# A change to a kernel

A Trainium2 kernel in raw Bass. Each change is traced through the code before it is run; then its result is given, and at the end why.

## The inputs

From the reference program:

~~~python
D_MODEL = 1024
BATCH = 1
SEQ = 1024
DEPTH = 2
GRID_W = 64
CTX_LEN = 256
HEAD_DIM = 64
BLOCK = 128
WINDOW = 128
ATTN_SCALE = HEAD_DIM ** -0.5
ROPE_THETA = 10000.0
AXIS_FREQS = HEAD_DIM // 4
A_HEADS = 4
A_KV_HEADS = 2
B_HEADS = 4
B_KV_HEADS = 2
C_HEADS = 8
C_HEAD_DIM = 64
C_INNER = C_HEADS * C_HEAD_DIM
C_GROUPS = 2
C_STATE = 128
C_CONV = 5
C_CHUNK = 128
C_CONV_CH = C_INNER + 2 * C_GROUPS * C_STATE
MIX_WIDTH = (A_HEADS + B_HEADS) * HEAD_DIM + C_INNER
PROJ_SIZES = (A_HEADS * HEAD_DIM, A_KV_HEADS * HEAD_DIM, A_KV_HEADS * HEAD_DIM,
              B_HEADS * HEAD_DIM, B_KV_HEADS * HEAD_DIM, B_KV_HEADS * HEAD_DIM,
              C_INNER, C_CONV_CH, 2 * C_HEADS)
IN_COLS = sum(PROJ_SIZES)
D_FF = -(-8 * D_MODEL // (3 * 256)) * 256
DEEPNORM_ALPHA = (2 * DEPTH) ** 0.25
DEEPNORM_BETA = (8 * DEPTH) ** -0.25
LN_EPS = 1e-5
RMS_EPS = 1e-6
F32 = jnp.float32
kernel_name = 'hybrid_hymba_dit_prefix_block'
_drawn_inputs = setup_inputs
def setup_inputs(seed: int = 0) -> dict:
    key = jax.random.key(seed)
    ks = jax.random.split(key, 23)
    nrm = lambda k, shape, scale: jax.random.normal(k, shape, F32) * scale
    dt0 = jnp.exp(jax.random.uniform(ks[13], (DEPTH, 2, C_HEADS), F32, math.log(1e-3), math.log(1e-1)))
    return {
        'x': nrm(ks[0], (BATCH, SEQ, D_MODEL), 1.0),
        'c': nrm(ks[1], (BATCH, D_MODEL), 1.0),
        'ctx': nrm(ks[2], (BATCH, CTX_LEN, D_MODEL), 1.0),
        'c_ctx': nrm(ks[3], (D_MODEL,), 1.0),
        'w_ada': nrm(ks[4], (DEPTH, D_MODEL, 6 * D_MODEL), 0.5 * D_MODEL ** -0.5),
        'b_ada': nrm(ks[5], (DEPTH, 6 * D_MODEL), 0.01),
        'w_in': nrm(ks[6], (DEPTH, D_MODEL, IN_COLS), D_MODEL ** -0.5),
        'sink': nrm(ks[7], (DEPTH, A_HEADS), 0.5),
        'q_gain': 1.0 + nrm(ks[8], (DEPTH, HEAD_DIM), 0.02),
        'k_gain': 1.0 + nrm(ks[9], (DEPTH, HEAD_DIM), 0.02),
        'conv_w': nrm(ks[10], (DEPTH, C_CONV, C_CONV_CH), C_CONV ** -0.5),
        'conv_b': nrm(ks[11], (DEPTH, C_CONV_CH), 0.01),
        'a_log': jnp.log(jax.random.uniform(ks[12], (DEPTH, 2, C_HEADS), F32, 1.0, 16.0)),
        'dt_bias': dt0 + jnp.log(-jnp.expm1(-dt0)),
        'd_skip': 1.0 + nrm(ks[14], (DEPTH, C_HEADS), 0.02),
        'gnorm_w': 1.0 + nrm(ks[15], (DEPTH, C_INNER), 0.02),
        'w_out': nrm(ks[16], (DEPTH, MIX_WIDTH, D_MODEL), DEEPNORM_BETA * MIX_WIDTH ** -0.5),
        'ln1_g': 1.0 + nrm(ks[17], (DEPTH, D_MODEL), 0.02),
        'ln1_b': nrm(ks[18], (DEPTH, D_MODEL), 0.01),
        'ln2_g': 1.0 + nrm(ks[19], (DEPTH, D_MODEL), 0.02),
        'ln2_b': nrm(ks[20], (DEPTH, D_MODEL), 0.01),
        'w_gu': nrm(ks[21], (DEPTH, D_MODEL, 2 * D_FF), D_MODEL ** -0.5),
        'w_down': nrm(ks[22], (DEPTH, D_FF, D_MODEL), DEEPNORM_BETA * D_FF ** -0.5),
    }
def setup_inputs(seed=0):
    import zlib
    import numpy as np
    out = dict(_drawn_inputs(seed))
    spreads = {}
    factors = {'ctx': 8.0,
     'c_ctx': 4.588,
     'b_ada': 8.0,
     'sink': 64.0,
     'q_gain': 8.0,
     'k_gain': 8.0,
     'conv_b': 8.0,
     'd_skip': 35.859,
     'gnorm_w': 30.076,
     'ln1_b': 4.07,
     'ln2_b': 4.028}
    for name, (base, spread) in spreads.items():
        noise = np.random.default_rng([zlib.crc32(name.encode()), seed]).standard_normal(out[name].shape)
        drawn = base * np.exp(spread * noise) if base else spread * noise
        out[name] = __import__('jax').numpy.asarray(drawn.astype(out[name].dtype))
    for name, factor in factors.items():
        out[name] = (out[name] * factor).astype(out[name].dtype)
    return out
~~~

## The kernel

This version passes the check below. Parts that the changes do not touch are left out, as marked.

~~~python
from contextlib import ExitStack
import numpy as np
import concourse.bass as bass
from concourse import mybir
ALU = mybir.AluOpType
ACT = mybir.ActivationFunctionType
AX = mybir.AxisListType
F32 = mybir.dt.float32
F32R = mybir.dt.float32r
P = 128
D = 1024
SEQ = 1024
# ... lines 13 to 16 left out
HD = 64
HEADS = 4
CH = 8
GROUPS = 2
CONV = 5
D_FF = 2816
KT = D // P
TT = TOK // P
# ... lines 25 to 31 left out
CHUNKS = ((0, 512), (512, 512), (SEQ, CTX))
ORDER = (2, 0, 1)
IDENT, UPTO, FROM, AFTER, BEFORE, ONES, MEAN, BLOCK64, ROT, MASKS = (P * j for j in range(10))
# ... lines 35 to 41 left out
DTB = SINK + HEADS
# ... lines 43 to 59 left out
    first, second = (r // quarter) % 2 == 0, (r // quarter) % 2 == 1
# ... lines 61 to 81 left out
        at = self.at
# ... lines 83 to 102 left out
        self.mixab = at("mix_ab", [P, 4, TT, P], F32, kb=90)
        self.mixc = at("mix_c", [P, TT, 512], F32, kb=150)
# ... lines 105 to 107 left out
    def at(self, name, shape, dtype, kb=None, low=None):
        off = self.base + low if kb is None else self.top + int(kb * 1024)
        return self.nc.alloc_sbuf_tensor_at(name, shape, dtype, offset=off)
    def sem(self, name):
        self.stage_sems.append(self.nc.alloc_semaphore(name))
        return self.stage_sems[-1]
# ... lines 114 to 117 left out
    def c(self, col, n=P):
        return self.const[:, col:col + n]
    def bank(self, b, n=512):
        return self.ps[:, 512 * b:512 * b + n]
# ... lines 122 to 127 left out
        self.tiles_in, self.ada = tiles_in, ada
# ... lines 129 to 131 left out
def raw(t):
    return t.bitcast(F32)
def three_pass(pe, out, w_hi, w_lo, h_hi, h_lo, first, last):
    pe.matmul(out, w_hi, h_hi, start=first, stop=False)
    pe.matmul(out, w_hi, h_lo, start=False, stop=False)
    return pe.matmul(out, w_lo, h_hi, start=False, stop=last)
# ... lines 138 to 159 left out
    def __init__(self, pl, l, first, end, scale_tiles, conditions=2, product_kb=144):
        self.conditions = conditions
        self.pl, self.l, self.first, self.end, self.scale_tiles = pl, l, first, end, scale_tiles
# ... lines 163 to 173 left out
        pl, a = self.pl, self.pl.a
# ... lines 175 to 177 left out
    def load(self, sp, r):
        n = self.SLOTS
        for s in range(n):
            sp.wait_ge(self.tile_done, r * n + (s + 1))
            sp.dma_start(self.w[s][:, :], self.pl.a["w_ada"][self.l, r * n + (s + self.first)]) \
                .then_inc(self.w_in[s], 16)
# ... lines 184 to 186 left out
    def sums(self, dve, r):
        n = self.SLOTS
        for s in range(n):
            dve.wait_ge(self.w_in[s], r * 16 + 16)
            dve.wait_ge(self.tile_done, r * n + (s + n))
            tile = r * n + (s + self.first)
            for c in range(self.conditions):
                done = self.tile_done if c == self.conditions - 1 else self.first_done
                dve.scalar_tensor_tensor(out=self.product[:, :], in0=self.w[s][:, :], scalar=1.0,
                                         in1=self.cond[:, c, :], op0=ALU.mult, op1=ALU.mult,
                                         accum_out=self.pl.mod[:, tile, c:c + 1]).then_inc(done, 1)
                if c < self.conditions - 1:
                    dve.wait_ge(done, r * n + (s + 1))
    def finish(self, dve, begin=None):
        pl, begin = self.pl, self.first if begin is None else begin
# ... lines 202 to 205 left out
        bias = pl.bada[:, begin:self.end].unsqueeze(2).broadcast_to([P, count, 2])
# ... lines 207 to 225 left out
    ada = Modulation(pl, 0, SH1, SC2, SC2)
# ... lines 227 to 229 left out
    consts_in, spilled, plus_one, biased, scaled, rounded, kept, rest = (pl.sem(f"open_{x}") for x in (
        "consts_in", "spilled", "plus_one", "biased", "scaled", "rounded", "kept", "rest"))
# ... lines 232 to 254 left out
        def rest_of(k):
            dve.wait_ge(rounded, k + 1)
            dve.tensor_tensor(pl.lo[:, k, :], tmp[k % 3][:, :], raw(pl.hi[:, k, :]), ALU.subtract) \
                .then_inc(rest, 1)
# ... lines 259 to 298 left out
    def __init__(self, pl, tag, raw_kb=(167, 171), hi_kb=(175, 179), lo_kb=(183, 187)):
        self.raw = [pl.at(f"wraw{tag}{s}", [P, D], F32, kb=raw_kb[s]) for s in range(2)]
        self.hi = [pl.at(f"whi{tag}{s}", [P, KT, P], F32R, kb=hi_kb[s]) for s in range(2)]
        self.lo = [pl.at(f"wlo{tag}{s}", [P, KT, P], F32R, kb=lo_kb[s]) for s in range(2)]
        self.one = pl.small[:, 2:3].broadcast_to([P, D])
# ... lines 304 to 306 left out
    def load(self, sp, at, src):
        sp.wait_ge(self.ready, at.n + 1)
        sp.dma_start(self.raw[at.par][:, :], src).then_inc(self.loaded[at.par], 16)
# ... lines 310 to 327 left out
    def split(self, pool, at, done):
        w, hi, lo = self.raw[at.par][:, :], self.hi[at.par], self.lo[at.par]
        hi, lo = (t[:, :, :].rearrange("p k n -> p (k n)") for t in (hi, lo))
        pool.wait_ge(self.loaded[at.par], at.half * 16 + 16)
        pool.wait_ge(done, at.n + 1)
        pool.tensor_tensor(hi, w, self.one, ALU.mult).then_inc(self.rounded, 1)
        pool.wait_ge(self.rounded, at.n + 1)
        pool.tensor_tensor(lo, w, raw(hi), ALU.subtract).then_inc(self.ready, 1)
def multiply_block(pl, pe, ring, at, chunks, full, taken, ready=None, order=ORDER):
# ... lines 337 to 364 left out
PADDED = (2, 514, SEQ + 6)
# ... lines 366 to 368 left out
        tr = pe.transpose(pl.bank(bank)[:, t * P:(t + 1) * P], src[:, p0:p0 + P], pl.c(IDENT))
# ... lines 370 to 372 left out
        self.pl, self.l, self.last, self.lead = pl, l, last, lead
# ... lines 374 to 380 left out
        self.full = [pl.sem(f"{tag}_full{c}") for c in range(3)]
        self.taken = [pl.sem(f"{tag}_taken{c}") for c in range(3)]
        self.vst = pl.at(f"{tag}_vst", [P, TOK + 8], F32, kb=150 if self.opening else 153.5)
        self.turned, self.stored, self.prm_in, self.table_in, self.v_rounded = (
            pl.sem(f"{tag}_{x}") for x in ("turned", "stored", "prm_in", "table_in", "v_rounded"))
        self.ada = lead.ada or other_modulation(pl, l)
# ... lines 387 to 394 left out
        t0, tn = CHUNKS[c]
# ... lines 396 to 398 left out
    def load(self, sp, at):
        self.ring.load(sp, at, self.pl.a["w_in"][self.l, at.n])
# ... lines 401 to 405 left out
        pl, ada, begun = self.pl, self.ada, self.begun
# ... lines 407 to 429 left out
        pl, vst = self.pl, self.vst
# ... lines 431 to 451 left out
        t0, tn = CHUNKS[c]
# ... lines 453 to 458 left out
    def evictions(self, act, before=None):
        ada = self.ada
# ... lines 461 to 482 left out
        pl, ada = self.pl, self.ada
# ... lines 484 to 533 left out
    squared, summed, rooted, inverted, normed = (pl.sem(f"{tag}_{x}") for x in
                                                 ("squared", "summed", "rooted", "inverted", "normed"))
# ... lines 536 to 694 left out
            def turn(m):
                t, c = turns_b[m]
                t0, tn = CHUNKS[c]
                if m >= 2:
                    dve.wait_ge(done[1], m - 1)
                if t == K:
                    dve.wait_ge(normed, NK)
                    dve.tensor_tensor(xc_b[m % 2][:, :], pl.qk[:, qk_slot(t), t0:t0 + tn], rope[:, 0, t0:t0 + tn],
                                      ALU.mult).then_inc(with_cos[1], 1)
                else:
                    dve.scalar_tensor_tensor(out=xc_b[m % 2][:, :], in0=pl.qk[:, qk_slot(t), t0:t0 + tn],
                                             scalar=gain_q, in1=rope[:, 0, t0:t0 + tn],
                                             op0=ALU.mult, op1=ALU.mult).then_inc(with_cos[1], 1)
                dve.wait_ge(rotated[1], m + 1)
                dve.tensor_tensor(xs_b[m % 2][:, :], pl.bank(4 + m % 2, tn), rope[:, 1, t0:t0 + tn],
                                  ALU.mult).then_inc(with_sin[1], 1)
                dve.wait_ge(with_cos[1], m + 1)
                dve.wait_ge(with_sin[1], m + 1)
                if t != K:
                    dve.wait_ge(squared, squares.index((t, c)) + 1)
                dve.tensor_tensor(pl.qk[:, qk_slot(t), t0:t0 + tn], xc_b[m % 2][:, :], xs_b[m % 2][:, :], ALU.add) \
                    .then_inc(done[1], 1)
# ... lines 717 to 738 left out
def attend(pl, l, last):
# ... lines 740 to 751 left out
    turned = [pl.at(f"{tag}_turned{s}", [P, TT, 2, P], F32R, kb=150 + 10 * s) for s in range(2)]
    plain = [pl.at(f"{tag}_plain{s}", [P, TT, P], F32, kb=150 + 10 * s) for s in range(2)]
# ... lines 754 to 811 left out
        def scores(self, t0=0, n=None):
# ... lines 813 to 830 left out
        first, end = groups[w.kind][g]
        return turned[w.par][:, first:end, rest, :]
    def turned_source(w, g):
        first, end = groups[w.kind][g]
        return pl.bank(w.turned_bank(g), (end - first) * P).rearrange("p (t q) -> p t q", q=P)
    with nc.Block() as block:
# ... lines 837 to 1014 left out
        def _(act):
            def exponent(w):
# ... lines 1017 to 1024 left out
                if w.group == 0:
                    act.activation(es[w.h], pl.prm[:, SINK + w.h:SINK + w.h + 1], ACT.Exp,
                                   bias=nm[w.h]).then_inc(es_done, 1)
# ... lines 1028 to 1034 left out
            def turned_copy(w, g):
                act.wait_ge(t_full, w.all + (g + 1))
                first, end = groups[w.kind][g]
                out = turned_part(w, g, 0) if w.group == 1 else plain[w.par][:, first:end, :]
                act.activation(out, turned_source(w, g), ACT.Copy).then_inc(turned_out, 1)
# ... lines 1040 to 1056 left out
def project_ssd(pl, l, last):
# ... lines 1058 to 1066 left out
    full = [pl.sem(f"{tag}_full{c}") for c in range(3)]
# ... lines 1068 to 1074 left out
    turned = pl.sem(f"{tag}_turned")
    stored = pl.sem(f"{tag}_stored")
    z_out, z_ahead = pl.z_out, 64 * l
    FW, BW = slice(0, CH), slice(CH, 2 * CH)
# ... lines 1079 to 1083 left out
    sums = (((AFTER, dend, FW), (BEFORE, dend, BW), (UPTO, eac, FW)),
# ... lines 1085 to 1093 left out
    flat = [x for n in range(13) for x in turns[n]]
    number = {x: q for q, x in enumerate(flat)}
    through = {of: max(q for x, q in number.items() if x[0] == of) + 1 for of, _ in flat}
    parts = ((SEQ, CTX, (2,)), (0, 510, (0,)), (510, 514, (0, 1)))
    per_block = len(parts) * CONV
    ada = Modulation(pl, 0, SC2, 6 * KT, SC2, product_kb=110) if l == 0 else None
    def count(of, c):
        return sum(c in chunks_of(k) for k in kinds[:of + 1])
    with nc.Block() as block:
        @block.sync
        def _(sp):
# ... lines 1105 to 1110 left out
            def body(at):
                ring.load(sp, at, a["w_in"][l, 8 + sources[at.n]])
                if 3 <= at.n < 6:
                    z_store(at.n - 2)
# ... lines 1115 to 1122 stand in the diff
        def _(pool):
            pool.sem_inc(ring.ready, 2)
# ... lines 1125 to 1129 left out
            over(pool, segments[1:], chunks_of, lambda at: ring.split(pool, at, full[1]), start=2)
        @block.tensor
        def _(pe):
            pe.sem_inc(full[1], 2)
            def body(at):
                multiply_block(pl, pe, ring, at, chunks_of(at.kind), full, taken)
                for of, c in turns[at.n]:
                    q = number[of, c]
                    if of == "sum":
# ... lines 1139 to 1143 left out
                        mm.then_inc(turned, 1)
                        continue
                    if kinds[of] in ("z", "dt"):
                        src = pad[of % 2]
# ... lines 1148 to 1151 left out
                    for t in range(CHUNKS[c][1] // P):
                        tok = CHUNKS[c][0] + t * P
                        if kinds[of] in ("z", "dt"):
                            src = pad[of % 2][:, PADDED[c] + t * P:PADDED[c] + (t + 1) * P]
                        elif kinds[of] == "x":
                            src = u[:, tok:tok + P]
                        else:
                            src = pl.bt[:, of - 8, tok:tok + P]
                        tr = pe.transpose(pl.bank(6 + q % 2)[:, t * P:(t + 1) * P], src, pl.c(IDENT))
                    tr.then_inc(turned, 1)
            over(pe, segments, chunks_of, body)
        @block.scalar
        def _(act):
            for c in range(3):
                act.sem_inc(taken[c], 2)
            act.sem_inc(stored, 2)
            ring.round_first(act)
            def take(at, c):
# ... lines 1170 to 1172 left out
                wait_full(act, full, at, c)
# ... lines 1174 to 1177 left out
                act.activation(pad[at.par][:, PADDED[c]:PADDED[c] + tn], pl.bank(3 * at.par + c, tn),
                               ACT.Silu if at.kind == "z" else ACT.Copy).then_inc(taken[c], 1)
            def store(of, c):
                q = number[of, c]
                act.wait_ge(turned, q + 1)
                if of == "sum":
                    for j, (_, dst, cols) in enumerate(sums[c]):
                        n = TT * 2 * CH
                        src = pl.bank(6 + q % 2)[:, n * j:n * (j + 1)].rearrange("p (t h) -> p t h", t=TT)
                        if dst is eac:
                            act.activation(pl.dtr[:, :, cols], src[:, :, cols], ACT.Copy)
                        ins = act.activation(dst[:, :, cols], src[:, :, cols], ACT.Exp)
                    ins.then_inc(stored, 1)
# ... lines 1191 to 1193 left out
                src = pl.bank(6 + q % 2, tn).rearrange("p (t d) -> p t d", d=P)
# ... lines 1195 to 1200 left out
                elif kinds[of] == "dt":
                    dst, src = pl.dtr[:, tt, :], src[:, :, P - 2 * CH:P]
                else:
                    if ada is not None and of == 4:
                        act.wait_ge(ada.tile_done, ada.end - ada.first + ada.SLOTS)
                    dst = pl.xb[:, tt, (of - 4) * P:(of - 3) * P]
                act.activation(dst, src, ACT.Copy).then_inc(stored, 1)
            def body(at):
# ... lines 1209 to 1221 left out
                if at.n == 1:
                    act.wait_ge(step, 2)
                    act.activation(decay[:, :, :], size[:, :, :], ACT.Exp, scale=-1.0).then_inc(acted, 1)
                    act.activation(av[:, :], pl.prm[:, ALOG:ALOG + 2 * CH], ACT.Exp).then_inc(acted, 1)
# ... lines 1226 to 1229 left out
        def _(dve):
            ring.rest_first(dve)
            done = [0]
            def chain(ins):
                done[0] += 1
                ins.then_inc(step, 1)
                dve.wait_ge(step, done[0])
            dve.wait_ge(stored, through[0] + 2)
            bias = pl.prm[:, DTB:DTB + 2 * CH].unsqueeze(1).broadcast_to([P, TT, 2 * CH])
            chain(dve.tensor_tensor(biased[:, :, :], pl.dtr[:, :, :], bias, ALU.add))
            chain(dve.scalar_tensor_tensor(out=size[:, :, :], in0=biased[:, :, :], scalar=-1.0,
# ... lines 1241 to 1248 stand in the diff
            chain(dve.tensor_tensor(dend[:, :, :], decay[:, :, :], dend[:, :, :], ALU.subtract))
            chain(dve.reciprocal(eac[:, :, :], size[:, :, :]))
# ... lines 1251 to 1254 left out
                                           in1=dend[:, :, :], op0=ALU.max, op1=ALU.add))
            chain(dve.scalar_tensor_tensor(out=dta[:, :, :], in0=dt[:, :, :], scalar=-1.0,
# ... lines 1257 to 1263 stand in the diff
            dve.tensor_tensor(wde[:, :, :], dt[:, :, :], dend[:, :, :], ALU.mult)
            dve.wait_ge(cleared, 2)
            dve.wait_ge(z_out, z_ahead + 48)
            for m in range(8):
                n = m + 4
                w = pl.prm[:, CONVW + CONV * m:CONVW + CONV * (m + 1)]
                if m >= 1:
                    if kinds[n - 1] == "x":
                        dve.wait_ge(turned, through[n - 1])
                    else:
                        dve.wait_ge(smooth, m)
                for j in range(CONV):
                    for q, (t0, tn, need) in enumerate(parts):
# ... lines 1277 to 1280 left out
                        src, out = pad[n % 2][:, s0:s0 + tn], u[:, t0:t0 + tn]
                        if j == 0:
                            dve.tensor_scalar(out, src, w[:, 0:1], pl.prm[:, CONVB + m:CONVB + m + 1],
                                              ALU.mult, ALU.add).then_inc(tapped, 1)
                        else:
                            dve.wait_ge(tapped, m * per_block + (j - 1) * len(parts) + q + 1)
                            dve.scalar_tensor_tensor(out=out, in0=src, scalar=w[:, j:j + 1], in1=out,
                                                     op0=ALU.mult, op1=ALU.add).then_inc(tapped, 1)
def scan(pl, l, last):
    nc = pl.nc
    tag = f"s{l}"
    at = pl.at
# ... lines 1293 to 1300 stand in the diff
    ident = at(f"{tag}_ident", [P, P], F32R, kb=189)
    fold, low, high = (at(f"{tag}_{x}", [P, n], F32, kb=kb)
                       for x, n, kb in (("fold", 32, 189.5), ("low", CH, 189.625), ("high", CH, 189.6875)))
    sign, one = (at(f"{tag}_{x}", [P, 2], F32, kb=kb) for x, kb in (("sign", 189.75), ("one", 189.78125)))
    both = lambda name, shape, kb0, kb1: [at(f"{tag}_{name}{s}", [P, *shape], F32, kb=kb)
                                          for s, kb in enumerate((kb0, kb1))]
    e_f, e_b = both("ef", [CH, P], 34, 170), both("eb", [CH, P], 38, 174)
# ... lines 1308 to 1314 left out
    FW, BW = slice(0, CH), slice(CH, 2 * CH)
    def sem(name):
        return pl.sem(f"{tag}_{name}")
    cleared = sem("cleared")
    def heads(t):
        return t.rearrange("p (h d) -> p h d", h=CH)
    def per_head(t, c, cols):
        return t[:, c, cols].unsqueeze(2).broadcast_to([P, CH, HD])
    xb = pl.xb
    staged1, s_full, scaled1, h_done = sem("staged1"), sem("s_full"), sem("scaled1"), sem("h_done")
# ... lines 1325 to 1331 stand in the diff
    output = lambda o: o - skipped if skipped <= o < TT else None
    outs = [chunk(o) for o in range(TT) if output(o) is not None]
    rounds = [outs[r:r + 4] for r in range(0, len(outs), 4)]
    b_of = lambda c, g: xb[:, c, 512 + P * g:512 + P * (g + 1)]
    with nc.Block() as block:
        @block.sync
        def _(sp):
            sp.wait_ge(pl.z_out, 64 * (l + 1))
            for o in range(skipped, TT):
                y = output(o)
                if y >= 2:
                    sp.wait_ge(q["y_done"], y - 1)
# ... lines 1344 to 1349 stand in the diff
                c = TT - 1 - o
                pool.tensor_tensor(heads(xde[o % 2][:, :]), heads(xb[:, c, 0:512]), per_head(wde, c, BW),
# ... lines 1352 to 1389 left out
        def _(pe):
            def backward(o):
# ... lines 1392 to 1395 left out
                for g in range(GROUPS):
# ... lines 1397 to 1399 left out
            def turn(r):
                if r == 0:
                    pe.wait_ge(q["sides_in"], 4)
                else:
                    pe.wait_ge(q["kept"], r)
                for i, c in enumerate(rounds[r]):
                    tr = pe.transpose(pl.bank(5)[0:ROWS, P * i:P * (i + 1)],
                                      raw(sides[:, c, :, :, :]).rearrange("p a b h -> p (a b h)"), pl.c(IDENT))
                tr.then_inc(q["turned"], 1)
            def segments(o):
                y = output(o)
                if y is None:
                    return
# ... lines 1413 to 1418 stand in the diff
                    for g in range(GROUPS):
# ... lines 1420 to 1422 left out
                        mm = pe.matmul(out, picks[y % 2][:, d, :],
                                       steps[y % 2][:, 4 * g:4 * g + 4, :].rearrange("p h l -> p (h l)"),
                                       start=False, stop=True)
                    mm.then_inc(q["seg_full"], 1)
            def products(o):
# ... lines 1428 to 1433 left out
                for g in range(GROUPS):
# ... lines 1435 to 1466 left out
            def diagonal(o):
# ... lines 1468 to 1474 left out
                else:
                    pe.wait_ge(q["kept"], len(rounds))
# ... lines 1477 to 1497 left out
        def _(act):
            def keep(r):
                n = P * len(rounds[r])
                act.wait_ge(q["turned"], r + 1)
                act.activation(turned_sides[:, 4 * P * r:4 * P * r + n], pl.bank(5)[0:ROWS, 0:n], ACT.Copy) \
                    .then_inc(q["kept"], 1)
            def build_steps(o):
# ... lines 1505 to 1507 left out
                if y == 0:
                    act.wait_ge(q["folded"], 10)
                else:
                    act.wait_ge(q["seg_full"], 2 * y - 2)
# ... lines 1512 to 1521 stand in the diff
                y = output(o)
# ... lines 1523 to 1526 left out
                for d, (e, done) in enumerate(((e_f, "exp_f"), (e_b, "exp_b"))):
# ... lines 1528 to 1530 left out
            def squares(o):
# ... lines 1532 to 1534 left out
                if y >= 1:
                    act.wait_ge(q["sq_done"], y * 2)
                act.wait_ge(q["y_done"], y + 1)
                c = chunk(o)
                for g in range(GROUPS):
                    act.activation(sq[:, 256 * g:256 * (g + 1)], pl.mixc[:, c, 256 * g:256 * (g + 1)],
                                   ACT.Square, accum_out=pl.ssq[:, c, g:g + 1]).then_inc(q["sq_done"], 1)
            plain = lambda d: pl.dtr[:, :, CH * d:CH * (d + 1)]
            for d in range(2):
                for i in range(2):
                    act.activation(sides[:, :, i, 2 * d, :], plain(d), ACT.Copy).then_inc(q["sides_hi"], 1)
# ... lines 1546 to 1561 left out
        def _(dve):
            def gated(o):
# ... lines 1564 to 1567 left out
                for e, done in ((e_f[s], "exp_f"), (e_b[s], "exp_b")):
                    dve.wait_ge(q[done], y + 1)
                    for k in range(GROUPS):
                        half = e[:, 4 * k:4 * k + 4, :]
                        product = pl.bank(4)[:, P * k:P * (k + 1)].unsqueeze(1).broadcast_to([P, 4, P])
                        ins = dve.tensor_tensor(half, half, product, ALU.mult)
                ins.then_inc(q["e_done"], 1)
# ... lines 1575 to 1601 left out
            def close(o):
# ... lines 1603 to 1613 left out
                dve.tensor_tensor(pl.mixc[:, c, :], t1[:, :], zt[s][:, :], ALU.mult).then_inc(q["y_done"], 1)
# ... lines 1615 to 1637 left out
                dve.tensor_copy(ident[:, :], pl.c(IDENT)).then_inc(q["shut_in"], 1)
# ... lines 1639 to 1643 left out
            dve.sem_inc(q["folded"], 1)
# ... lines 1645 to 1667 left out
class Norm:
# ... lines 1669 to 1672 left out
        self.pl, self.chunks, self.gcol, self.bcol, self.sc, self.sh = pl, chunks, gcol, bcol, sc, sh
# ... lines 1674 to 1679 left out
        t0, tn = CHUNKS[c]
# ... lines 1681 to 1684 left out
        t0, tn = CHUNKS[c]
# ... lines 1686 to 1689 left out
        pl, g, b = self.pl, self.pl.prm[:, self.gcol:self.gcol + KT], self.pl.prm[:, self.bcol:self.bcol + KT]
# ... lines 1691 to 1719 left out
    def rest(self, dve, c, k):
        dve.wait_ge(self.h_in[c], k + 1)
        dve.wait_ge(self.hi_in[c], k + 1)
        dve.scalar_tensor_tensor(out=self.tile(c, k, self.pl.lo), in0=self.tile(c, k, self.pl.lo_f32),
                                 scalar=self.bm[:, k, self.who(c)], in1=raw(self.tile(c, k, self.pl.hi)),
                                 op0=ALU.add, op1=ALU.subtract).then_inc(self.split[c], 1)
# ... lines 1726 to 1735 left out
    def root(self, act, c):
        act.wait_ge(self.var_full[c], 1)
        act.activation(self.inverse(c), self.pl.bank(3 + c, CHUNKS[c][1]), ACT.Sqrt,
                       bias=self.pl.small[:, 1:2]).then_inc(self.rooted[c], 1)
    def shift(self, act, c, between=None):
        for k in range(KT):
            act.wait_ge(self.h_in[c], k + 1)
            act.activation(self.tile(c, k, self.pl.hi), self.tile(c, k, self.pl.lo_f32), ACT.Identity,
                           bias=self.bm[:, k, self.who(c)]).then_inc(self.hi_in[c], 1)
# ... lines 1745 to 1781 left out
        self.raw = [pl.at(f"{tag}_wraw{s}", [P, D], F32, kb=170 + 4 * s) for s in range(2)]
        self.hi = [pl.at(f"{tag}_whi{s}", [P, D], F32R, kb=kb) for s, kb in enumerate((162, 150, 154))]
        self.lo = [pl.at(f"{tag}_wlo{s}", [P, D], F32R, kb=kb) for s, kb in enumerate((166, 178, 182))]
        self.early = [pl.at(f"{tag}_wearly{s}", [P, D], F32, kb=kb) for s, kb in enumerate((150, 158))]
def project_out(pl, l, last):
    nc, a = pl.nc, pl.a
    tag = f"o{l}"
    early, late = ([0] if last else [2, 0]), [1]
    tiles = LT if last else TT
    width = SEQ if last else TOK
    rs = pl.at(f"{tag}_rs", [P, 2, TT, GROUPS], F32, kb=194)
    w_raw = [pl.at(f"{tag}_wraw{s}", [P, D], F32, kb=140 + 4 * s) for s in range(2)]
    w_hi = [pl.at(f"{tag}_whi{s}", [P, KT, P], F32R, kb=170 + 4 * s) for s in range(2)]
    w_lo = [pl.at(f"{tag}_wlo{s}", [P, KT, P], F32R, kb=178 + 4 * s) for s in range(2)]
    flat = lambda t: t[:, :, :].rearrange("p k n -> p (k n)")
    ffn = pl.ffn
    def sem(name):
        return pl.sem(f"{tag}_{name}")
    w_loaded = [sem(f"w_loaded{s}") for s in range(2)]
    w_rounded, w_ready, late_rounded = sem("w_rounded"), sem("w_ready"), sem("late_rounded")
    full = {c: sem(f"full{c}") for c in early + late}
    taken = {c: sem(f"taken{c}") for c in early + late}
    rooted, inverted, x_in, x_late_in = sem("rooted"), sem("inverted"), sem("x_in"), sem("x_late_in")
    normed, turned, rounded, rest = ([sem(f"{x}{p}") for p in range(2)]
# ... lines 1806 to 1818 stand in the diff
        return pl.bank(3 * (m % 2) + c if m < KT else (1, 4, 6, 7)[m % 4], CHUNKS[c][1])
    def tile_of(m):
# ... lines 1821 to 1823 left out
    loads = [tile_of(m) for m in range(2 * KT) if m not in (KT, KT + 1)]
    with nc.Block() as block:
# ... lines 1826 to 1832 stand in the diff
            load(1)
            def load_x(tiles_in, cols, signal):
# ... lines 1835 to 1837 left out
            sp.wait_ge(turned[0], 4 * len(early))
            for c in early:
                load_x(slice(2, 6), slice(CHUNKS[c][0], sum(CHUNKS[c])), x_in)
            for m in range(2, KT + 2):
                load(m)
                if m == 6:
                    sp.wait_ge(turned[1], 4)
                    load_x(slice(2, 6), slice(512, SEQ), x_late_in)
            sp.wait_ge(rest[1], len(items[1]))
            for s in range(2):
                sp.dma_start(ffn.early[s][:, :], a["w_ffn"][l, 0, s]).then_inc(next_in[s], 16)
            for m in range(KT + 2, len(loads)):
                load(m)
            sp.wait_ge(next_in[1], 16)
# ... lines 1852 to 1857 stand in the diff
                pool.wait_ge(w_loaded[p % 2], 16 * (p // 2 + 1))
                if 2 <= p < KT:
                    pool.wait_ge(full[0], p - 1)
                elif p >= KT:
                    pool.wait_ge(late_rounded, p - KT + 1)
                    pool.tensor_tensor(lo, w_raw[p % 2][:, :], raw(hi), ALU.subtract).then_inc(w_ready, 1)
                    return
# ... lines 1865 to 1871 stand in the diff
            for p in range(KT + 1, len(loads)):
                split(p)
        @block.tensor
        def _(pe):
# ... lines 1876 to 1894 stand in the diff
                    if 2 <= m < KT:
# ... lines 1896 to 1910 stand in the diff
            for c in early:
                pe.wait_ge(norm.x_paired[c], KT // 2)
                norm.mean(pe, c)
            multiply(KT + 1)
            norm.variance(pe, early[0])
            multiply(KT + 2)
            if not last:
                norm.variance(pe, 0)
            for m in range(KT + 3, 2 * KT):
                multiply(m)
        @block.scalar
        def _(act):
            act.activation(rs[:, 0, 0:tiles, :], pl.ssq[:, 0:tiles, :], ACT.Sqrt, scale=1.0 / 256.0,
# ... lines 1924 to 1929 stand in the diff
                                   scale=1.0 if k < 4 else gnorm(k)).then_inc(rounded[p], 1)
            act.wait_ge(next_in[0], 16)
            act.activation(ffn.hi[0][:, :], ffn.early[0][:, :], ACT.Copy).then_inc(next_rounded, 1)
            def round_late(p):
                act.wait_ge(w_loaded[p % 2], 16 * (p // 2 + 1))
                act.wait_ge(full[1], p - KT + 1)
                act.activation(flat(w_hi[(p + 1) % 2]), w_raw[p % 2][:, :], ACT.Copy).then_inc(late_rounded, 1)
# ... lines 1937 to 1947 left out
            else:
# ... lines 1949 to 1951 left out
                norm.shift(act, 0, {4: lambda: round_late(12)})
# ... lines 1953 to 1963 stand in the diff
                out, hi = pl.lo[:, k, t0:t0 + tn], raw(pl.hi[:, k, t0:t0 + tn])
                dve.wait_ge(rounded[p], n + 1)
                if k < 4:
                    dve.tensor_tensor(out, pl.bank(gather_bank(p, n), tn), hi, ALU.subtract).then_inc(rest[p], 1)
                else:
                    dve.scalar_tensor_tensor(out=out, in0=pl.bank(gather_bank(p, n), tn), scalar=gnorm(k),
                                             in1=hi, op0=ALU.mult, op1=ALU.subtract).then_inc(rest[p], 1)
            def evict(m):
                n = tile_of(m)
                for c in early if m < KT else late:
# ... lines 1974 to 1976 left out
                    dve.wait_ge(full[c], m % KT + 1)
# ... lines 1978 to 1982 left out
                                  ALU.add).then_inc(pairs_late, 1)
# ... lines 1984 to 1997 stand in the diff
                    for c in early:
# ... lines 1999 to 2001 left out
            dve.tensor_tensor(ffn.lo[0][:, :], ffn.early[0][:, :], raw(ffn.hi[0][:, :]), ALU.subtract) \
# ... lines 2003 to 2012 left out
            whole(norm.rest, early[0])
# ... lines 2014 to 2031 left out
class TailNorm:
    PAIRS = KT // 2
    ada = None
    def __init__(self, pl, l, spans, names):
        self.pl, self.l, self.spans = pl, l, spans
# ... lines 2037 to 2049 left out
        t0, tn = self.spans[c]
# ... lines 2051 to 2057 left out
    def pair(self, eng, c, j, signal=None):
        eng.wait_ge(self.down_taken, self.taken_at + self.order.index(c) * KT + 2 * j + 2)
# ... lines 2060 to 2066 left out
        mm = pe.matmul(self.mean_bank(c), self.pl.c(MEAN), self.tile(c, j, self.pl.hi_f32),
                       start=(j == 0), stop=(j == self.PAIRS - 1))
# ... lines 2069 to 2083 left out
        mm = pe.matmul(self.var_bank(c), self.pl.c(MEAN), self.sq_pair(c, j), start=(j == 0),
                       stop=(j == self.PAIRS - 1))
# ... lines 2086 to 2114 left out
        self.whole_even, self.whole_odd, self.hi_in, self.split, self.split_late = (
            {c: pl.sem(f"{tag}_{name}{c}") for c in self.order}
            for name in ("whole_even", "whole_odd", "hi_in", "split", "split_late"))
# ... lines 2118 to 2185 left out
        pl, nxt = self.pl, self.next
        if c not in nxt.chunks_of("q0"):
            return
        ring, (t0, tn) = nxt.ring, CHUNKS[c]
# ... lines 2190 to 2223 left out
        return act.activation(out, self.tile(c, k), ACT.Identity, bias=self.bm[:, k, self.who(c)],
                              scale=self.gm[:, k, self.who(c)])
# ... lines 2226 to 2231 left out
        k, t0, t1 = self.STORES[m]
        at = [store[0] for store in self.STORES[1:5]].index(k)
# ... lines 2234 to 2290 left out
        pl, g, b = self.pl, self.pl.prm[:, LN2G:LN2G + KT], self.pl.prm[:, LN2B:LN2B + KT]
# ... lines 2292 to 2371 left out
        pl = self.pl
# ... lines 2373 to 2420 left out
        pl = self.pl
# ... lines 2422 to 2447 left out
        pl = self.pl
# ... lines 2449 to 2483 left out
        self.pl, self.l = pl, l
# ... lines 2485 to 2497 left out
    def load(self, act, c, i, s):
        act.wait_ge(self.done, i * 4 + (s + 1 - 4))
        tile = i * 4 + (s - 4 - c * G1)
        act.dma_start(self.w[:, :], self.pl.a["w_ada"][self.l, tile]).then_inc(self.w_in, 16)
# ... lines 2502 to 2509 left out
        pl = self.pl
# ... lines 2511 to 2513 left out
        bias = pl.bada[:, 0:G1].unsqueeze(2).broadcast_to([P, G1, 2])
# ... lines 2515 to 2523 left out
    early, late = chunks[:-1], chunks[-1:]
# ... lines 2525 to 2537 left out
    ada = None if last else LaterModulation(pl, l + 1)
    end = n_iter - 1
    loops = [(1, end, None)] if last else [(1, 5, 0), (5, 9, 1), (9, end, None)]
    def sem(name):
        return pl.sem(f"{tag}_{name}")
# ... lines 2543 to 2570 left out
            def split(number, par, place):
                hi, lo = w.hi[place][:, :], w.lo[place][:, :]
                pool.tensor_tensor(hi, w.raw[par][:, :], one, ALU.mult).then_inc(rounded, 1)
                pool.wait_ge(rounded, number)
                pool.tensor_tensor(lo, w.raw[par][:, :], raw(hi), ALU.subtract).then_inc(ready, 1)
# ... lines 2576 to 2805 left out
        pl = Plan(nc, ctx, arrays)
        pl.xb = pl.at("xb_tok", [P, TT, 768], F32, kb=110)
        pl.bt = pl.at("b_feat", [P, GROUPS, TOK], F32, kb=80)
# ... lines 2809 to 2877 left out
~~~

## The check

Each version is built for the chip and then run in the instruction-level simulator with its race detector on. The run must end, and the outputs must be finite and agree with the reference within bounds. A version can fail by a data race, a semaphore race, a deadlock, NaN or inf, wrong values, a read of memory that it has not written, or a refusal by the build. The simulator fills memory that was never written with NaN and refuses most reads of bytes that still belong to an earlier tile. The race detector takes semaphore waits and drains, with what follows from them, as order. Queue order serves between TensorE's matmuls and transposes, except in the row-tile case below; on another engine it does not order a compute instruction's write after an earlier compute instruction's read, whatever the distance. It also counts as data races, when nothing orders them, two engines on one PSUM bank and 32-partition quadrant, reads included; two matmuls from different row tiles of one tiling mode into one bank and quadrant; and two Pool instructions in which different Q7 cores both read or both write the same 16 partitions, the cores being counted from each operand's start partition. A wait on an engine's compute instruction covers its earlier compute instructions. Most reads of SBUF or PSUM bytes last written under another tensor's name are refused, padding included.

## Change 1, to the kernel above

~~~diff
--- before.py
+++ after.py
@@ -1115,8 +1115,8 @@
                 if ada is not None:
                     if at.n == 1:
                         ada.start(sp)
-                    for r in {1: (0,), 3: (1,), 4: (2, 3)}.get(at.n, ()):
-                        ada.load(sp, r)
+                    if 1 <= at.n < 5:
+                        ada.load(sp, at.n - 1)
             over(sp, segments, chunks_of, body)
             z_store(12)
         @block.gpsimd
@@ -1241,8 +1241,7 @@
                                            in1=biased[:, :, :], op0=ALU.mult, op1=ALU.max))
             if ada is not None:
                 dve.wait_ge(ada.cond_ready, 1)
-                for r in (0, 1):
-                    ada.sums(dve, r)
+                ada.sums(dve, 0)
             dve.wait_ge(acted, 1)
             chain(dve.tensor_scalar(size[:, :, :], decay[:, :, :], 1.0, None, ALU.add))
             chain(dve.tensor_scalar(dend[:, :, :], size[:, :, :], -1.0, None, ALU.add))
@@ -1257,7 +1256,7 @@
                                            in1=av[:, :].unsqueeze(1).broadcast_to([P, TT, 2 * CH]),
                                            op0=ALU.mult, op1=ALU.mult))
             if ada is not None:
-                for r in (2, 3):
+                for r in (1, 2, 3):
                     ada.sums(dve, r)
                 ada.finish(dve)
             dve.wait_ge(stored, through["sum"] + 2)
@@ -1293,8 +1292,8 @@
     hb = at(f"{tag}_hb", [P, TT + 1, 512], F32, kb=0)
     zt = [at(f"{tag}_z{s}", [P, 512], F32, kb=22 + 2 * s) for s in range(2)]
     ROWS = 8 * CH
-    steps = [at(f"{tag}_steps{i}", [ROWS, CH, P], F32R, kb=26 + 4 * i) for i in range(2)]
-    picks = [at(f"{tag}_picks{i}", [ROWS, 2, P], F32R, kb=68 + i) for i in range(2)]
+    steps = [at(f"{tag}_steps{i}", [P, CH, P], F32R, kb=26 + 4 * i) for i in range(2)]
+    picks = [at(f"{tag}_picks{i}", [P, 2, P], F32R, kb=68 + i) for i in range(2)]
     sides = at(f"{tag}_sides", [P, TT, 2, 4, CH], F32R, kb=52)
     turned_sides = at(f"{tag}_turned_sides", [ROWS, TT * P], F32, kb=63)
     shut = [at(f"{tag}_shut{d}", [P, 4, P], F32R, kb=kb) for d, kb in enumerate((74, 184))]
@@ -1325,7 +1324,7 @@
     z_in = [sem(f"z_in{s}") for s in range(2)]
     names = ("xfe_in", "xd_in", "skip_in", "steps_in", "seg_full", "exp_f", "exp_b", "g_full", "e_done",
              "st_full", "h_scaled", "hf_done", "off_full", "diag_full", "y1", "y2", "y3", "y4", "y5", "y_done",
-             "sq_done", "sides_hi", "sides_in", "turned", "kept", "folded", "shut_in")
+             "sq_done", "sides_hi", "sides_in", "turned", "kept", "folded", "shut_in", "padded")
     q = {n: sem(n) for n in names}
     skipped = TT - LT if last else 0
     chunk = lambda o: LT + o if o < TT - LT else o - (TT - LT)
@@ -1344,6 +1343,9 @@
                 sp.dma_start(zt[o % 2][:, :], pl.z_dram[:, chunk(o), :]).then_inc(z_in[o % 2], 16)
         @block.gpsimd
         def _(pool):
+            for i in range(2):
+                pool.memset(raw(steps[i][ROWS:P, :, :]), 0.0).then_inc(q["padded"], 1)
+                pool.memset(raw(picks[i][ROWS:P, :, :]), 0.0).then_inc(q["padded"], 1)
             for o in range(TT - 1):
                 if o >= 2:
                     pool.wait_ge(s_full, o - 1)
@@ -1413,6 +1415,7 @@
                 pe.wait_ge(q["steps_in"], y + 1)
                 if y == 0:
                     pe.wait_ge(q["shut_in"], 3)
+                    pe.wait_ge(q["padded"], 4)
                 for d, exp in enumerate(("exp_f", "exp_b")):
                     if y >= 1:
                         pe.wait_ge(q[exp], y)
@@ -1512,10 +1515,10 @@
                 act.wait_ge(q["kept"], y // 4 + 1)
                 src = turned_sides[:, P * y:P * (y + 1)]
                 for d in range(2):
-                    act.activation(picks[y % 2][:, d, :], src, ACT.Identity, bias=one[0:ROWS, d:d + 1],
+                    act.activation(picks[y % 2][0:ROWS, d, :], src, ACT.Identity, bias=one[0:ROWS, d:d + 1],
                                    scale=sign[0:ROWS, d:d + 1])
                 for h in range(CH):
-                    ins = act.activation(steps[y % 2][:, h, :], src, ACT.Identity, bias=high[0:ROWS, h:h + 1],
+                    ins = act.activation(steps[y % 2][0:ROWS, h, :], src, ACT.Identity, bias=high[0:ROWS, h:h + 1],
                                          scale=low[0:ROWS, h:h + 1])
                 ins.then_inc(q["steps_in"], 1)
             def exponents(o):
@@ -1806,13 +1809,16 @@
                                      for x in ("normed", "turned", "rounded", "rest"))
     next_in = [sem(f"next_in{s}") for s in range(2)]
     next_rounded, next_split = sem("next_rounded"), sem("next_split")
+    first_rounded, first_ready = sem("first_rounded"), sem("first_ready")
+    diag = pl.at(f"{tag}_diag", [P, 6, GROUPS, P], F32, kb=120)
+    plain = 4 * len(early)
     norm = first_norm(pl, l, "e", early)
     pairs_late = sem("pairs_late")
     late_pairs = pl.norm_tiles[-1][1]
     items = [[(k, c) for k in range(KT) for c in early], [(k, c) for k in range(KT) for c in late]]
     tiles_of = [[t for c in part for t in range(CHUNKS[c][0] // P, sum(CHUNKS[c]) // P)] for part in (early, late)]
     def gather_bank(p, n):
-        return n % 8 if p == 0 else (6, 7, 1, 4)[n % 4]
+        return n if p == 0 and n < plain else (6, 7, 1, 4)[n % 4]
     def gnorm(k):
         return pl.prm[:, GNORM + k - 4:GNORM + k - 3]
     def block_bank(m, c):
@@ -1826,7 +1832,9 @@
         @block.sync
         def _(sp):
             def load(m):
-                if m >= 2:
+                if m == 2:
+                    sp.wait_ge(first_ready, 1)
+                elif m > 2:
                     sp.wait_ge(w_ready, m - 1)
                 sp.dma_start(w_raw[m % 2][:, :], a["w_out"][l, loads[m]]).then_inc(w_loaded[m % 2], 16)
             load(0)
@@ -1852,6 +1860,12 @@
         @block.gpsimd
         def _(pool):
             one = pl.small[:, 2:3].broadcast_to([P, D])
+            def diagonals(pool):
+                pool.wait_ge(inverted, 1)
+                for i, t in enumerate(tiles_of[0]):
+                    pool.tensor_tensor(diag[:, i, :, :], pl.c(IDENT).unsqueeze(1).broadcast_to([P, GROUPS, P]),
+                                       rs[:, 1, t, :].unsqueeze(2).broadcast_to([P, GROUPS, P]), ALU.mult) \
+                        .then_inc(normed[0], 1)
             def split(p):
                 slot = p % 2 if p < KT else (p + 1) % 2
                 hi, lo = flat(w_hi[slot]), flat(w_lo[slot])
@@ -1865,7 +1879,11 @@
                 pool.tensor_tensor(hi, w_raw[p % 2][:, :], one, ALU.mult).then_inc(w_rounded, 1)
                 pool.wait_ge(w_rounded, p + 1)
                 pool.tensor_tensor(lo, w_raw[p % 2][:, :], raw(hi), ALU.subtract).then_inc(w_ready, 1)
-            for p in range(KT + 1):
+            pool.sem_inc(w_rounded, 1)
+            pool.sem_inc(w_ready, 1)
+            diagonals(pool)
+            split(1)
+            for p in range(2, KT + 1):
                 split(p)
             for c in early:
                 norm.square_pairs(pool, c)
@@ -1876,19 +1894,30 @@
             def turn(p, n):
                 k, c = items[p][n]
                 t0, tn = CHUNKS[c]
-                if k == 4 and c == items[p][0][1]:
-                    pe.wait_ge(normed[p], len(tiles_of[p]) * GROUPS)
-                if p == 0 and n >= 8:
-                    pe.wait_ge(rest[0], n - 7)
+                if k >= 4 and p == 0:
+                    pe.wait_ge(normed[0], tiles_of[0].index((t0 + tn) // P - 1) + 1)
+                elif k >= 4:
+                    pe.wait_ge(normed[1], len(tiles_of[1]) * GROUPS)
+                if p == 0 and n >= plain:
+                    pe.wait_ge(rest[0], plain if n < plain + 4 else n - 3)
                 if p == 1 and n >= 4:
                     pe.wait_ge(rest[1], n - 3)
                 for t in range(tn // P):
                     tok = t0 // P + t
-                    src = pl.mixab[:, k, tok, :] if k < 4 else pl.mixc[:, tok, (k - 4) * P:(k - 3) * P]
-                    tr = pe.transpose(pl.bank(gather_bank(p, n))[:, t * P:(t + 1) * P], src, pl.c(IDENT))
+                    out = pl.bank(gather_bank(p, n))[:, t * P:(t + 1) * P]
+                    if k < 4:
+                        tr = pe.transpose(out, pl.mixab[:, k, tok, :], pl.c(IDENT))
+                    elif p == 1:
+                        tr = pe.transpose(out, pl.mixc[:, tok, (k - 4) * P:(k - 3) * P], pl.c(IDENT))
+                    else:
+                        tr = pe.matmul(out, pl.mixc[:, tok, (k - 4) * P:(k - 3) * P],
+                                       diag[:, tiles_of[0].index(tok), (k - 4) // 2, :], start=True, stop=True)
                 tr.then_inc(turned[p], 1)
-            def multiply(m):
-                pe.wait_ge(w_ready, m + 1 if m < KT else max(KT, m - 1))
+            def multiply(m, ks=range(KT)):
+                if m == 0:
+                    pe.wait_ge(first_ready, 1)
+                else:
+                    pe.wait_ge(w_ready, m + 1 if m < KT else max(KT, m - 1))
                 slot = slot_of(m)
                 for c in early if m < KT else late:
                     t0, tn = CHUNKS[c]
@@ -1896,15 +1925,20 @@
                         pe.wait_ge(taken[c], m - 1)
                     elif m >= KT + 4:
                         pe.wait_ge(taken[c], m - KT - 3)
-                    for k in range(KT):
+                    for k in ks:
                         mm = three_pass(pe, block_bank(m, c), w_hi[slot][:, k, :], w_lo[slot][:, k, :],
                                         pl.hi[:, k, t0:t0 + tn], pl.lo[:, k, t0:t0 + tn], k == 0, k == KT - 1)
-                    mm.then_inc(full[c], 1)
-            for n in range(len(items[0])):
+                    if ks[-1] == KT - 1:
+                        mm.then_inc(full[c], 1)
+            for n in range(plain + 4):
                 turn(0, n)
+            multiply(0, range(4))
+            for n in range(plain + 4, len(items[0])):
+                turn(0, n)
+            multiply(1, range(4))
             pe.wait_ge(rest[0], len(items[0]))
             for m in range(KT):
-                multiply(m)
+                multiply(m, range(4 if m < 2 else 0, KT))
                 turn(1, m)
             pe.wait_ge(rest[1], len(items[1]))
             multiply(KT)
@@ -1924,6 +1958,9 @@
                            bias=pl.small[:, 0:1]).then_inc(rooted, 1)
             for p in range(2):
                 for n, (k, c) in enumerate(items[p]):
+                    if (p, n) == (0, plain):
+                        act.wait_ge(w_loaded[0], 16)
+                        act.activation(flat(w_hi[0]), w_raw[0][:, :], ACT.Copy).then_inc(first_rounded, 1)
                     t0, tn = CHUNKS[c]
                     act.wait_ge(turned[p], n + 1)
                     act.activation(pl.hi[:, k, t0:t0 + tn], pl.bank(gather_bank(p, n), tn), ACT.Copy,
@@ -1953,11 +1990,10 @@
                 round_late(13)
         @block.vector
         def _(dve):
-            def divide(p, first, end):
-                for t in tiles_of[p][first:end]:
-                    for g in range(GROUPS):
-                        m = pl.mixc[:, t, 256 * g:256 * (g + 1)]
-                        dve.tensor_scalar(m, m, rs[:, 1, t, g:g + 1], None, ALU.mult).then_inc(normed[p], 1)
+            def divide(t):
+                for g in range(GROUPS):
+                    m = pl.mixc[:, t, 256 * g:256 * (g + 1)]
+                    dve.tensor_scalar(m, m, rs[:, 1, t, g:g + 1], None, ALU.mult).then_inc(normed[1], 1)
             def rest_of(p, n):
                 k, c = items[p][n]
                 t0, tn = CHUNKS[c]
@@ -1984,14 +2020,17 @@
             dve.wait_ge(rooted, 1)
             dve.reciprocal(rs[:, 1, 0:tiles, :], rs[:, 0, 0:tiles, :]).then_inc(inverted, 1)
             dve.wait_ge(inverted, 1)
-            divide(0, 0, len(tiles_of[0]))
-            for n in range(len(items[0])):
+            for n in range(plain):
+                rest_of(0, n)
+            dve.wait_ge(first_rounded, 1)
+            dve.tensor_tensor(flat(w_lo[0]), w_raw[0][:, :], raw(flat(w_hi[0])), ALU.subtract).then_inc(first_ready, 1)
+            for n in range(plain, len(items[0])):
                 rest_of(0, n)
             norm.factors(dve)
             dve.wait_ge(x_in, 16 * (2 + len(early)))
             for m in range(KT):
                 if m < 4:
-                    divide(1, m, m + 1)
+                    divide(tiles_of[1][m])
                 evict(m)
                 rest_of(1, m)
                 if m % 2:
~~~

### Trace

1. Hunks in order.
- H1, H2, H3 (`project_ssd`): `ada.load` round r moves to `at.n = r + 1`. DVE runs `sums(0)` early and `sums(1..3)` late. Touches `tile_done`, `w_in`.
- H4: `steps` and `picks` grow from `[ROWS, ...]` (64 partitions) to `[P, ...]`, dtype F32R.
- H5, H6, H7: new semaphore `padded`. Pool memsets `raw(steps[i][64:128])` and `raw(picks[i][64:128])`. PE waits `padded >= 4` at y = 0.
- H8: ACT writes only `[0:ROWS]` of `picks` and `steps`.
- H9, H10 (`project_out`): `first_rounded`, `first_ready`, `diag` at kb 120, `plain`, new `gather_bank`.
- H11: SP `load(2)` waits `first_ready`.
- H12, H13: Pool `diagonals`; `split(0)` removed; `w_rounded` and `w_ready` pre-incremented.
- H14, H15: PE `turn` multiplies by `diag` for p = 0, k ≥ 4; `multiply` split by `ks`.
- H16: ACT rounds `w_hi[0]`.
- H17, H18: DVE drops `divide(0, ...)` and writes `w_lo[0]`.

2. H1 to H3. Does the new order deadlock? `load(r)` waits `tile_done >= r*n + s + 1`, and `sums(r)` waits `r*n + s + n`, so `tile_done` starts at n. `load(1)` slot 0 then needs n + 1, which is the first tile of `sums(0)`, still issued early. `load(2)` at `at.n = 3` needs `sums(1)`, now after the `acted` chain. That chain hangs on ACT at `at.n == 1` ("`act.wait_ge(step, 2)`") and lines 1226 to 1229, 1251 to 1254, which are left out. SP issues `ring.load` for 3 before blocking, so blocks 0 to 3 are supplied. In the printed lines DVE's wait for `through["sum"] + 2` comes after `ada.finish`. No printed cycle.

3. H4 to H8, space and values. Per partition `steps` is 8·128·4 = 4096 B and `picks` 2·128·4 = 1024 B, the same as before, so kb 26/30 and 68/69 keep their spacing. The matmul now contracts 128 rows; rows 64 to 127 are 0·0. Both operands start at partition 0. All four memsets precede "`pe.wait_ge(q["padded"], 4)`", and only 4 increments exist. ACT writes partitions 0 to 63, Pool 64 to 127, so they are disjoint. The four memsets start at partition 64 alike, so the same cores serve the same partitions among them. The next Pool instruction writes `xde` from partition 0: counted from start partitions, partitions 64 to 79 are written by core 0 in the memset and core 4 in that instruction. Lines 1350 to 1351 show no wait for o < 2 between them. Under the check's rule, "different Q7 cores both read or both write the same 16 partitions", this is a possible race; whether disjoint byte ranges exempt it is not stated.

4. H6, operand legality. In the printed lines the passing code writes F32R matmul operands through their F32R views: `pool.tensor_tensor(hi, w, self.one, ALU.mult)`, `dve.tensor_copy(ident[:, :], pl.c(IDENT))`, `act.activation(flat(w_hi...), ..., ACT.Copy)`. It spends a multiply by one to round, and in the printed lines uses `raw()` only to read. The new memsets write through `raw(...)`, an F32 view, and the matmul consumes those bytes as F32R. The Trainium skill, "DMA: Bandwidth & Descriptors", states that a float32r destination always casts, so the two dtypes are distinct to the toolchain. Whether the build refuses an F32 producer for an F32R operand, the Trainium skill does not say. The zeros are exact in either form. The suspicion stays open as a build risk.

5. H9, `diag`. Size 6·2·128·4 = 6144 B, kb 120 to 126. `mixab` covers kb 90 to 110 (4·10·512 B = 20 KiB), `w_raw` starts at 140, `xb` (110 to 140) belongs to the earlier stage. x tiles 2 to 6 are loaded in this stage (`load_x(slice(2, 6), ...)`) and the norm tiles are placed too; their offsets are left out. `tiles_of[0]` is [8, 9, 0, 1, 2, 3] or [0..3], at most 6. Pool waits `inverted >= 1` before reading `rs[:, 1]`. Value: out[f, j] = mixc[j, f]·rs[j], group `(k-4)//2` spans 256 columns, which matches the removed divide. Wait for c = 2: last tile 9, index 1, wait 2; c = 0: tile 3, index 5, wait 6. `normed[0]` reaches 6.

6. Banks, not last (early = [2, 0], plain = 8, 16 items). n = 0..7 use banks 0..7; n = 8..11 use 6, 7, 1, 4 after `rest[0] >= 8`. `multiply(0, range(4))` writes `block_bank(0, c)` = banks 2, 0, and reads `pl.hi`, `pl.lo` for k 0..3: covered by that wait on 8, since `rest_of` waits `rounded` first. n = 12 waits 9 (n = 8, bank 6 freed); n = 15 waits 12 (n = 11, bank 4). `multiply(1, range(4))` writes banks 5, 3. Open groups sit in 0, 2, 3, 5 and the turns in 1, 4, 6, 7, so no `start=True` clears an open group's bits, the hazard in the Trainium skill's "PSUM — Partial Sum Buffer". The rest waits `rest[0] >= 16`; `first` is k == 0 only, and `full` fires once per m.

7. Banks, last (early = [0], plain = 4, 8 items). n = 0..3 use banks 0..3, n = 4..7 use 6, 7, 1, 4 after `rest[0] >= 4`, which frees bank 1. `multiply(0)` uses bank 0, `multiply(1)` bank 3, both read out by then. `turn(1, m)` starts after `rest[0] >= 8`. Within a bank ACT then DVE are ordered by `rounded[p]`.

8. Weights. ACT waits `w_loaded[0] >= 16` at n = plain, writes `w_hi[0]` (kb 170); DVE waits `first_rounded`, writes `w_lo[0]` (kb 178), increments `first_ready`. SP `load(2)` waits it, which covers both reads of `w_raw[0]`. No cycle: ACT needs only `load(0)`; PE waits `first_ready` after turns up to plain + 3, which need `rest[0] >= plain`, issued before DVE's wait. `split(1)` waits `w_rounded >= 2` (pre-increment plus its own) and brings `w_ready` to 2, what `multiply(1)` and `load(3)` ask. No wait on `w_ready == 1` remains. `split(2)` waits `full[0] >= 1`, fired at the end of block 0, so `w_hi[0]` is free; `split(3)` waits 2.

9. SP order. "`sp.wait_ge(turned[0], 4 * len(early))`" precedes `load(2)` and needs turns below plain only. The x loads follow the last reads of `mixab`. If the destination of the early ones overlapped `diag`, nothing printed would order them against Pool's writes; that address is not printed. `x_in >= 16 * (2 + len(early))` is unchanged.

10. Removed divide. With it goes only DVE's `normed[0]` increments, now Pool's. `divide(tiles_of[1][m])` touches tiles 4..7, unread by p = 0 matmuls; `normed[1]` reaches 8 as waited. `mixc` early tiles stay undivided, and no printed later reader needs them divided.

11. Weighing. Counts, banks and values in `project_out` close. Open: the F32 memset feeding an F32R matmul, which would be met at build on every schedule but rests on builder behaviour not shown; the Pool pair of step 3; the unprinted neighbours of `diag`. The Pool pair follows from the check's own wording and printed lines: the memsets start at partition 64, the next Pool write starts at 0, and `padded` is waited only by PE. It is the best supported fault, so a data race in `scan` is forecast, with a build refusal second.

Verdict before the run: it fails with a data race (chance of passing: 30 in 100).

### Result

The version failed with a data race.

~~~text
RaceCondition: Serialization hazard (Pool instruction with Q7 core 0 writing SBUF partitions 64-79 then Pool instruction with Q7 core 4 writing SBUF partitions 64-79): the earlier instruction is Pool instruction #226 and engine Pool is only synchronized with Pool instructions through #222 when the current instruction issues; two Q7 cores both reading, or both writing, the same 16 SBUF partitions at the same time can corrupt data and hang the Pool engine (seen on trn2 hardware). Make the Pool engine wait for the earlier instruction's completion before it issues the current one.
Earlier instruction:
I-7834 :  PL Memset out=[dt.float32@s0_picks1_7777_set+16384:[[256, 64], [1, 256]]] mode=Const constant=0  update:S[s0_padded]++1
Current instruction:
I-7835 :  PL TensorTensor out=[dt.float32@s0_xde0_7804_set:[[512, 128], [1, 512]]] in=[dt.float32@xb_tok_73_set+6912:[[7680, 128], [1, 512]], dt.float32@step_wde_70_set+152:[[160, 128], [1, 8], [0, 64]]] op=AluOpType.mult  update:S[s0_staged1]++1
~~~

## Trying a fix

Step 3 found it: #226, the `picks1` memset, has core 0 on partitions 64-79, and the `xde0` product core 4; Pool is synchronized only through #222. Pool itself must wait for all four `padded` increments before its first product; PE's wait cannot supply that.

~~~diff
--- before.py
+++ after.py
@@ -1347,4 +1347,5 @@
                 pool.memset(raw(steps[i][ROWS:P, :, :]), 0.0).then_inc(q["padded"], 1)
                 pool.memset(raw(picks[i][ROWS:P, :, :]), 0.0).then_inc(q["padded"], 1)
+            pool.wait_ge(q["padded"], 4)
             for o in range(TT - 1):
                 if o >= 2:
~~~

The wait covers all four memsets, which need nothing from another engine, so it must end and no count changes. The memsets share start partition 64 and need no order among themselves. The build evidently accepted the F32 memsets, since the run reached the race detector. What remains is the part of `project_out` that this race may have hidden, above all the unprinted neighbours of `diag` at kb 120. Chance of passing: 82 in 100.

The patched version passed the check.

The run confirms that the wait cures the fault and that no other hunk fails the simulator's check beside it; no hunk was tested alone, and the patched version was not run on a chip. All four memsets could meet the first `xde` write under other cores, so the order is needed. Given up is the overlap of Pool's memsets with its first product. The printed lines show no second place to mend.

## Why change 1 failed

The deciding rule comes from the message: two Q7 cores must not write the same 16 partitions at once, even in different tensors, and the cores are counted from the start partition of each operand. In the passing kernel the same `xde` write opened the printed Pool block in `scan`, with no memset ahead of it.

The message reports corruption and hangs on trn2. The Trainium skill's "GPSIMD Engine Reference" agrees that consecutive Pool instructions are no barrier between cores. A chip run: not run.

The trace in hindsight. The forecast was right, and step 3 decided it. `xde` starting at partition 0 rests on the printed `xde[o % 2][:, :]`, and the message confirms it. Its doubt closes: disjoint bytes give no exemption.

Step 9 is false in "The x loads follow the last reads of `mixab`": the early loads wait on `turned[0]` only, and `turn(1, 0..3)` reads `mixab` tiles 4 to 7 later; only the late load waits `turned[1] >= 4`. Step 1 miscounts: the diff has 17 hunks, not 18, because what it calls H9 and H10 is one hunk, so its later numbers are one too high. Step 5's "x tiles 2 to 6" are tiles 2 to 5, since `slice(2, 6)` ends before 6. Its counts for `normed[0]` hold only when `last` is false: otherwise tile 3 has index 3, PE waits for 4, and `normed[0]` reaches 4.

Step 4's suspicion, F32 memsets feeding an F32R matmul, was no fault here: it was accepted by the build and stands in the patched version. Steps 2, 5 and 9 rested on left-out lines; the pass shows no deadlock and no reported `diag` overlap in the simulator.

To carry over. When a change adds a Pool instruction, compare the start partitions of its operands with those of its Pool neighbours. If different Q7 cores would then both read or both write the same 16 partitions, look for a wait on Pool itself, since a wait by the consuming engine alone does not order them.
